# A change to a kernel

A Trainium2 kernel in raw Bass. Each change is traced through the code before it is run; then its result is given, and at the end why.

## The inputs

From the reference program:

~~~python
D_MODEL = 1024
BATCH = 1
SEQ = 256
DEPTH = 2
CHUNK = 64
Q_BLOCK = 128
ROPE_THETA = 10000.0
EPS = 1e-6
A_HEADS = 4
A_HEAD_DIM = 64
A_V_DIM = 2 * A_HEAD_DIM
B_HEADS = 8
B_KV_HEADS = 2
B_HEAD_DIM = 64
WINDOW = 128
WINDOW_CHUNKS = WINDOW // CHUNK
A_Q = A_HEADS * 2 * A_HEAD_DIM
A_K = A_HEADS * 2 * A_HEAD_DIM
A_V = A_HEADS * A_V_DIM
B_Q = B_HEADS * B_HEAD_DIM
B_K = B_KV_HEADS * B_HEAD_DIM
B_V = B_KV_HEADS * B_HEAD_DIM
L0_IN = A_Q + A_K + A_V + B_Q + B_K + B_V
L0_OUT = A_V + B_Q
L0_SPLIT = (A_Q, A_Q + A_K, A_Q + A_K + A_V, A_Q + A_K + A_V + B_Q,
            A_Q + A_K + A_V + B_Q + B_K)
C_HEADS = 16
C_Q_RANK = 256
C_KV_RANK = 128
C_NOPE = 64
C_ROPE = 32
C_V = 64
C_QK = C_NOPE + C_ROPE
C_IN = C_Q_RANK + C_KV_RANK + C_ROPE
C_OUT = C_HEADS * C_V
D_FF = 2816
N_EXPERTS = 8
TOP_K = 2
D_FF_EXPERT = 3584
kernel_name = "hybrid_diff_swa_mla_moe_trunk"
_drawn_inputs = setup_inputs
def setup_inputs(seed: int = 0) -> dict:
    key = jax.random.key(seed)
    ks = jax.random.split(key, 32)
    def w(k, shape, fan_in):
        return jax.random.normal(k, shape, jnp.float32) * fan_in ** -0.5
    def gain(k, n):
        return 1.0 + 0.05 * jax.random.normal(k, (n,), jnp.float32)
    return {
        "x": jax.random.normal(ks[0], (BATCH, SEQ, D_MODEL), jnp.float32),
        "l0_norm_attn": gain(ks[1], D_MODEL),
        "l0_w_in": w(ks[2], (D_MODEL, L0_IN), D_MODEL),
        "l0_a_q_norm": gain(ks[3], A_HEAD_DIM),
        "l0_a_k_norm": gain(ks[4], A_HEAD_DIM),
        "l0_a_lambda": 0.1 * jax.random.normal(ks[5], (4, A_HEAD_DIM), jnp.float32),
        "l0_a_subln": gain(ks[6], A_V_DIM),
        "l0_b_q_norm": gain(ks[7], B_HEAD_DIM),
        "l0_b_k_norm": gain(ks[8], B_HEAD_DIM),
        "l0_b_sinks": 0.5 * jax.random.normal(ks[9], (B_HEADS,), jnp.float32),
        "l0_w_out": w(ks[10], (L0_OUT, D_MODEL), L0_OUT),
        "l0_norm_ffn": gain(ks[11], D_MODEL),
        "l0_ffn_w_gu": w(ks[12], (D_MODEL, 2 * D_FF), D_MODEL),
        "l0_ffn_w_down": w(ks[13], (D_FF, D_MODEL), D_FF),
        "l1_norm_attn": gain(ks[14], D_MODEL),
        "l1_c_w_in": w(ks[15], (D_MODEL, C_IN), D_MODEL),
        "l1_c_q_lora_norm": gain(ks[16], C_Q_RANK),
        "l1_c_kv_lora_norm": gain(ks[17], C_KV_RANK),
        "l1_c_w_uq": w(ks[18], (C_Q_RANK, C_HEADS * C_QK), C_Q_RANK),
        "l1_c_w_ukv": w(ks[19], (C_KV_RANK, C_HEADS * (C_NOPE + C_V)), C_KV_RANK),
        "l1_c_q_norm": gain(ks[20], C_QK),
        "l1_c_k_norm": gain(ks[21], C_QK),
        "l1_c_w_out": w(ks[22], (C_OUT, D_MODEL), C_OUT),
        "l1_norm_ffn": gain(ks[23], D_MODEL),
        "l1_router": w(ks[24], (D_MODEL, N_EXPERTS), D_MODEL),
        "l1_exp_w_gu": w(ks[25], (N_EXPERTS, D_MODEL, 2 * D_FF_EXPERT), D_MODEL),
        "l1_exp_w_down": w(ks[26], (N_EXPERTS, D_FF_EXPERT, D_MODEL), D_FF_EXPERT),
    }
def setup_inputs(seed=0):
    import zlib
    import numpy as np
    out = dict(_drawn_inputs(seed))
    spreads = {}
    factors = {'l0_b_q_norm': 4.691,
     'l0_b_k_norm': 4.711,
     'l0_b_sinks': 8.0,
     'l1_c_q_lora_norm': 3.955,
     'l1_c_kv_lora_norm': 3.08,
     'l1_c_q_norm': 8.0,
     'l1_c_k_norm': 4.146}
    for name, (base, spread) in spreads.items():
        noise = np.random.default_rng([zlib.crc32(name.encode()), seed]).standard_normal(out[name].shape)
        drawn = base * np.exp(spread * noise) if base else spread * noise
        out[name] = __import__('jax').numpy.asarray(drawn.astype(out[name].dtype))
    for name, factor in factors.items():
        out[name] = (out[name] * factor).astype(out[name].dtype)
    return out
~~~

## The kernel

This version passes the check below. Parts that the changes do not touch are left out, as marked.

~~~python
import math
import numpy as np
import concourse.bass as bass
from concourse import mybir
from contextlib import ExitStack
P = 128
D = 1024
SEQ = 256
NT = SEQ // P
KC = D // P
CHUNK = 64
EPS = 1e-6
A_HEADS, A_MAPS, HD, A_VD = 4, 2, 64, 128
B_HEADS, B_KV = 8, 2
ZA_Q, ZA_K, ZA_V = 0, 512, 1024
ZB_Q, ZB_K, ZB_V = 1536, 2048, 2176
L0_IN = 2304
N_QK_A, N_QK_B = 16, 10
C_HEADS, C_NOPE, C_ROPE, C_V = 16, 64, 32, 64
C_QK = C_NOPE + C_ROPE
# ... lines 21 to 26 left out
COLS = 512
RING = 6
SLOTS = 3
PIECE = 2048
def dense_pieces(name, rows, cols, order=None):
    out = []
    for n in order or range(-(-cols // COLS)):
        w = min(COLS, cols - n * COLS)
        step = min(rows // P, PIECE // w)
# ... lines 36 to 44 stand in the diff
IN1 = dense_pieces("w_in1", D, C_IN)
UQ = dense_pieces("w_uq", C_QR, C_HEADS * C_QK)
UKV = [("w_ukv", 0, 0, 1, 2048)]
OUT1 = dense_pieces("w_out1", D, D)
# ... lines 49 to 54 left out
        for kind in ("ffn_g", "ffn_u"):
# ... lines 56 to 75 left out
NU = len(EXP)
# ... lines 77 to 105 left out
SPLIT_BLOCKS = len(BLOCK0) - 2
# ... lines 107 to 119 left out
    return max(i0 for i0 in GATHERS if i0 <= i)
# ... lines 121 to 128 left out
    return uses[-1] if uses else None
def scatters_before(p, i):
    if p == 0:
        return 4 * sum(at < i for at in SCATTER_AT) + (4 if i > NE else 0)
# ... lines 133 to 142 stand in the diff
LO_AHEAD = {"AB": {2: (0, 0), 3: (0, 1)}, "C": {4: (0, 0), 5: (0, 1)}}
LO_LATE = {"AB": ((1, 0), (1, 1)), "C": ((1, 0), (1, 1))}
U0 = len(STREAM)
SLAB_HOMES = 15
# ... lines 147 to 156 left out
PLACE_AT = [(FREE_HOME, 2), (14, 1), (RING_PAIRS[0], 2), (15, 2), (17, 1), (RING_PAIRS[1], 2)]
# ... lines 158 to 160 left out
assert sum(n for _, n in PLACE_AT) == HOMES + len(EARLY) + 1
# ... lines 162 to 169 left out
        for q, (_, n) in enumerate(PLACE_AT):
# ... lines 171 to 175 left out
TRANSFERS = transfers()
TRANSFER_OF = [j for j, (_, m0, m1) in enumerate(TRANSFERS) for _ in range(m0, m1)]
assert len(TRANSFER_OF) == NE * NU
def home_of(m):
    q, m0, _ = TRANSFERS[TRANSFER_OF[m]]
# ... lines 181 to 198 left out
X_NORM0, X_MERGE0, X_NORM1 = 0, 4, 8
# ... lines 200 to 208 left out
def piece_halves(u):
    name, _, c0, c1, w = STREAM[u]
# ... lines 211 to 225 left out
R_NORM0, R_QK0, R_SUB, R_NORM1, R_NORM2, R_LORA, R_KQ1, R_NORM3 = 0, 2, 10, 12, 14, 16, 18, 22
R_COLS = [1, 1] + [n for n in IN0_HEADS for _ in range(NT)] + [4, 4, 1, 1, 1, 1, 2, 2, 16, 16, 16, 16, 1, 1]
R_OFF = [sum(R_COLS[:i]) for i in range(len(R_COLS))]
def build(nc, A):
    f32, f32r, i32 = mybir.dt.float32, mybir.dt.float32r, mybir.dt.int32
    ALU, ACT, AX = mybir.AluOpType, mybir.ActivationFunctionType, mybir.AxisListType
    ctx = ExitStack()
    with ctx:
# ... lines 234 to 253 left out
        ident = sb("ident", [P, P])
        stat = sb("stat", [P, sum(R_COLS)])
# ... lines 256 to 311 left out
        qkT0 = arena2[:, 0:13 * SEQ].rearrange("p (s n) -> p s n", s=13)
# ... lines 313 to 332 left out
        sq = arena3[:, 0:1024]
# ... lines 334 to 353 left out
        tab0 = tabs[:, 0:1024].rearrange("p (k t c d) -> p k t c d", k=4, t=NT, c=2)
        tab1 = [o.rearrange("p (t c) -> p t c", t=NT) for o in (misc[:, 0:128], tabs[:, 0:128])]
        PS = ctx.enter_context(nc.psum_tensor("PS", [P, 8, COLS], f32))
        def bank(b):
            return PS[:, b, :]
# ... lines 359 to 372 left out
        used = sem("pieces_used")
# ... lines 374 to 378 left out
        squared = sem("squared")
# ... lines 380 to 392 left out
        evacuated = sem("evacuated")
        qk_normed = sem("qk_normed")
        qk_transposed = sem("qk_transposed")
        qkT_ready = sem("qkT_ready")
        scored = sem("scored")
        first_tile = sem("first_tile_done")
        qkT_copied = sem("qkT_copied")
# ... lines 400 to 458 left out
        def _(sp):
# ... lines 460 to 521 left out
            def main_pass():
                e, at = 0, 0
                freed = [None] * PLACES
                for q, m0, m1 in TRANSFERS:
                    k, count = PLACE_AT[q]
                    tables = k == SLAB_HOMES and freed[q] is None
# ... lines 528 to 573 left out
        def _(pool):
            steps = [0]
            def link(ins):
                steps[0] += 1
                ins.then_inc(pool_step, 1)
                pool.wait_ge(pool_step, steps[0])
# ... lines 580 to 617 left out
            for t in range(NT):
                pool.wait_ge(evacuated, 11 + t)
                pool.wait_ge(squared, 17 + t)
# ... lines 621 to 634 left out
            pool.wait_ge(qk_normed, 6)
# ... lines 636 to 640 left out
            pool.tensor_tensor(zt[:, :, C_NOPE:], zt[:, :, C_NOPE:], tmp, ALU.add).then_inc(last_rotated, 1)
# ... lines 642 to 648 left out
        def _(a):
            steps = [0]
            def link(ins):
                steps[0] += 1
                ins.then_inc(act_step, 1)
                a.wait_ge(act_step, steps[0])
            def split_part(u, k):
                if k == 0:
                    a.wait_ge(ring_loaded[u % RING], 16 * (u // RING + 1))
                    if u >= SLOTS:
                        a.wait_ge(used, u - SLOTS + 1)
                halves = piece_halves(u)
                for o0, o1, g in halves[k]:
                    hi, src = w_hi[:, u % SLOTS, o0:o1], ring[:, ring_slot(u), o0:o1]
# ... lines 663 to 670 left out
            def split_ahead(u):
                v = u + SLOTS
                if v < U0:
                    split_piece(v, piece_floats(STREAM[v]))
            def after(u, task=None):
                if task is not None:
                    a.wait_ge(used, u + 1)
                    task()
                split_ahead(u)
            def split_bank(i, dst, src):
                a.wait_ge(transposed, i + 1)
                a.activation(dst, src, ACT.Copy).then_inc(hi_split, 1)
# ... lines 683 to 686 left out
                for c in range(4 * g, 4 * g + 4):
                    ins = a.activation(hT_hi[:, c, t * P:(t + 1) * P], bank(b)[:, (c % 4) * P:(c % 4 + 1) * P], ACT.Copy,
                                       scale=gains[:, c:c + 1])
                ins.then_inc(hi_split, 1)
# ... lines 691 to 697 stand in the diff
                    a.wait_ge(bias_ready, s0 // 2 + i + 1)
                    if kind == "C" and i == 3:
                        a.wait_ge(last_rotated, 1)
                    elif kind == "C" and i == 5:
                        a.wait_ge(qk_transposed, 24)
                    elif i >= 2 and not (kind == "C" and i == 2):
                        a.wait_ge(probs_transposed, s0 + (4 if kind == "C" and i == 4 else 2 * i - 2))
                        if kind == "C" and i > 5:
                            a.wait_ge(probs_summed, i - 5)
                    sm = small[kind][:, i % (2 if kind == "AB" else 4), :]
                    for s in range(2):
# ... lines 709 to 711 left out
                        for m in range(2):
                            o, c = 2 * m + s, 4 * j + 2 * s + m
                            ins = a.activation(probs_of(kind, i)[:, s, m, :], scores_of(kind, i)[:, m, s, :], ACT.Exp,
                                               bias=sm[:, 4 + o:5 + o], scale=q_scale[:, 0, t, c:c + 1],
                                               accum_out=sm[:, 8 + o:9 + o] if kind == "AB" or t == 0 else None)
                        ins.then_inc(exp_done, 1)
                def copy_probs(j):
                    t, p = j // 8, j % 8
                    nb = (t + 1) * (1 if kind == "AB" and p < 4 else 2)
                    a.wait_ge(probs_transposed, s0 + j + 1)
                    if j >= 2:
                        a.wait_ge(pv_done, s0 + j - 1)
# ... lines 724 to 726 left out
                    if kind == "AB" and p == 5 and t == 0:
                        a.wait_ge(pv_done, s0 + 8 * t + 4)
# ... lines 729 to 732 left out
                        ins.then_inc(squared, 1)
# ... lines 734 to 736 left out
                def steps_of_heads():
# ... lines 738 to 754 left out
                    split_part(ahead[0] + SLOTS, 1)
# ... lines 756 to 758 left out
                    split_part(ahead[1] + SLOTS, 0)
                    split_part(ahead[1] + SLOTS, 1)
                    copies(7)
                exps(0)
# ... lines 763 to 769 stand in the diff
                        exps(j + 2)
                    if j in HI_AHEAD[kind]:
                        i, k = HI_AHEAD[kind][j]
                        split_part(ahead[i] + SLOTS, k)
# ... lines 774 to 779 left out
                if kind == "C":
                    split_ahead(ahead[2])
            a.dma_start(ident[:, :], A["ident"]).then_inc(ident_loaded, 16)
# ... lines 783 to 797 left out
            def evacuate(dst, b, scale):
                a.activation(dst, b, ACT.Copy, scale=scale).then_inc(evacuated, 1)
            for i, (_, n, c0, c1, w) in enumerate(IN0):
                def task():
                    q = IN0_ORDER.index(n)
                    for t in range(NT):
                        if q == 0:
                            a.wait_ge(rstd_ready, R_NORM0 + t + 1)
                        dst, src = z[:, t, n * COLS:n * COLS + w], bank((4 + 2 * q + t) % 8)[:, 0:w]
                        if n * COLS == ZB_Q:
                            dst = dst.rearrange("p (s m d) -> p m s d", s=4, m=2)
                            src = src.rearrange("p (m s d) -> p m s d", s=4, m=2)
                        evacuate(dst, src, stat[:, R_OFF[R_NORM0 + t]:R_OFF[R_NORM0 + t] + 1])
                    if q < 4:
                        a.wait_ge(evacuated, 2 * q + 2)
                        for t in range(NT):
# ... lines 814 to 827 stand in the diff
                        a.wait_ge(lam_exp, 1)
# ... lines 829 to 835 stand in the diff
                    split_ahead(i)
            def copy_heads(i, dst, b):
# ... lines 838 to 849 stand in the diff
            split_half(X_NORM1, 0, 0, 2)
            split_half(X_NORM1 + 1, 1, 0, 3)
            split_ahead(f0 - 2)
            split_half(X_NORM1 + 2, 0, 1, 2)
# ... lines 854 to 857 left out
            split_ahead(f0 - 1)
            for i, (name, k, c0, c1, w) in enumerate(FFN):
# ... lines 860 to 890 left out
            for t in range(NT):
                if t == 0:
                    a.wait_ge(first_tile, F_IN1)
                else:
                    a.wait_ge(used, first(IN1) + len(IN1))
# ... lines 896 to 900 left out
                a.wait_ge(evacuated, 11 + t)
                o = R_OFF[R_LORA + t]
                for c0, c1, acc in ((0, C_QR, stat[:, o:o + 1]), (C_QR, C_QR + C_KVR, stat[:, o + 1:o + 2]),
                                    (C_QR + C_KVR, C_IN, k_rope[:, t, 64:65])):
                    ins = a.activation(hflat[:, C_IN * t + c0:C_IN * t + c1], z1[:, t, c0:c1], ACT.Square,
                                       accum_out=acc)
                ins.then_inc(squared, 1)
                split_ahead(first(IN1) + t)
            for t in range(NT):
# ... lines 910 to 912 left out
                else:
                    a.wait_ge(used, first(UKV) + 1)
                kb = k1[:, t, :].rearrange("p (s n) -> p s n", n=C_QK)
                o = R_OFF[R_LORA + t]
                for n in range(4):
                    src = bank(4 * t + n).rearrange("p (s n) -> p s n", n=C_NOPE + C_V)
                    a.activation(kb[:, 4 * n:4 * n + 4, 0:C_NOPE], src[:, :, 0:C_NOPE], ACT.Copy,
                                 scale=stat[:, o + 1:o + 2]).then_inc(k_ready, 1)
# ... lines 921 to 923 left out
                a.activation(k_sq.rearrange("p (s n) -> p s n", n=C_NOPE), kb[:, :, 0:C_NOPE], ACT.Square)\
                    .then_inc(squared, 1)
                if t == 0:
                    split_ahead(first(UKV))
            def query_copies(t):
# ... lines 929 to 931 left out
                else:
                    a.wait_ge(used, first(UQ) + len(UQ))
                o = R_OFF[R_LORA + t]
                for n in range(3):
                    a.activation(q1[t][:, n * COLS:(n + 1) * COLS], bank(4 * t + n), ACT.Copy,
                                 scale=stat[:, o:o + 1]).then_inc(q_evac, 1)
            def query_squares(t):
# ... lines 939 to 941 left out
                a.activation(q_sq[t], q1[t].rearrange("p (b n) -> p b n", b=2), ACT.Square).then_inc(q_squared, 1)
            def last_values():
                vb = v1[:, 1, :].rearrange("p (s n) -> p s n", n=C_V)
                o = R_OFF[R_LORA + 1]
                for n in range(4):
                    src = bank(4 + n).rearrange("p (s n) -> p s n", n=C_NOPE + C_V)
# ... lines 948 to 950 left out
            def transposed_heads(t, q, groups):
                for g in groups:
                    src = bank(HEAD_BANKS[t, q][g])[0:C_QK, :].rearrange("p (s n) -> p s n", s=4)
                    a.wait_ge(qk_transposed, 8 + 8 * t + 4 * q + g + 1)
                    a.activation((kT1, qT1)[q][0:C_QK, 4 * g:4 * g + 4, t * P:(t + 1) * P], src, ACT.Copy,
                                 scale=gains[0:C_QK, G_QK:G_QK + 1] if q else 1.0).then_inc(qkT_ready, 1)
# ... lines 957 to 1085 left out
        def _(v):
            steps = [0]
            def link(ins):
                steps[0] += 1
                ins.then_inc(dve_step, 1)
                v.wait_ge(dve_step, steps[0])
            def split_part(u, k):
                halves = piece_halves(u)
                v.wait_ge(hi_ready, 2 * u + (k + 1 if len(halves) == 2 else 2))
                for o0, o1, g in halves[k]:
                    lo, src = w_lo[:, u % SLOTS, o0:o1], ring[:, ring_slot(u), o0:o1]
# ... lines 1097 to 1106 left out
            def split_ahead(u):
                w = u + SLOTS
                if w < U0:
                    split_piece(w, piece_floats(STREAM[w]))
# ... lines 1111 to 1132 left out
            def norm_mean(r, nsq, t):
                v.wait_ge(squared, nsq + t + 1)
                mean_square(r + t, 1.0 / D)
            def rotate(zt, nh, width, lead, half, cos, sin, between=None):
                s = zt.rearrange("p (s n) -> p s n", n=width)
                tmp = rope_tmp[:, 0:nh * 2 * half].rearrange("p (s n) -> p s n", n=2 * half)
                link(v.tensor_tensor(tmp[:, :, 0:half], s[:, :, lead + half:lead + 2 * half],
                                     bc(sin[:, 0:half], 1, nh), ALU.mult))
                link(v.tensor_tensor(tmp[:, :, half:2 * half], s[:, :, lead:lead + half],
                                     bc(sin[:, half:2 * half], 1, nh), ALU.mult))
                if between:
                    between()
                link(v.tensor_tensor(s[:, :, lead:], s[:, :, lead:], bc(cos, 1, nh), ALU.mult))
                return v.tensor_tensor(s[:, :, lead:], s[:, :, lead:], tmp, ALU.add)
            def query_scale(t, c0, r, nh, scale):
                s = stat[:, R_OFF[r]:R_OFF[r] + nh]
                link(v.tensor_scalar(q_scale[:, 0, t, c0:c0 + nh], s, scale, None, ALU.mult))
                link(v.tensor_scalar(q_scale[:, 1, t, c0:c0 + nh], s, -scale, None, ALU.mult))
            def attention(s0, kind, ahead, i0):
                def front(i):
# ... lines 1153 to 1157 left out
                    v.wait_ge(scored, s0 // 2 + i + 1)
                    ins = v.memset(sc[0:CHUNK, :, :, nk - CHUNK:nk], NEG)
                    if kind == "AB" and j >= 2:
# ... lines 1161 to 1167 left out
                        v.wait_ge(bias_ready, s0 // 2 + i + 1)
# ... lines 1169 to 1176 left out
                def back(i):
# ... lines 1178 to 1181 left out
                    v.wait_ge(exp_done, s0 + 2 * i + 2)
                    if kind == "C":
                        if t == 1:
                            v.tensor_reduce(fields[:, 2], probs_of(kind, i).rearrange("p s m n -> p m s n"),
                                            AX.X, ALU.add).then_inc(probs_summed, 1)
# ... lines 1187 to 1192 left out
                    else:
# ... lines 1194 to 1196 left out
                        for s in range(2):
                            p0, p1 = probs[:, i % 2, s, 0, 0:nk], probs[:, i % 2, s, 1, 0:nk]
                            v.scalar_tensor_tensor(out=p0, in0=p1, scalar=sm[:, 28 + s:29 + s], in1=p0,
                                                   op0=ALU.mult, op1=ALU.add).then_inc(probs_ready, 1)
# ... lines 1201 to 1204 left out
                def sub_mean(t):
                    v.wait_ge(squared, 11 + t)
                    v.wait_ge(sums_kept, 2 * t + 2)
                    sub = stat[:, R_OFF[R_SUB + t]:R_OFF[R_SUB + t] + A_HEADS]
                    v.scalar_tensor_tensor(out=sub, in0=sub, scalar=1.0 / A_VD, in1=rinv[:, t, 8:8 + A_HEADS],
                                           op0=ALU.mult, op1=ALU.add).then_inc(ms_ready, 1)
                def final(t, g):
                    v.wait_ge(pv_done, s0 + 8 * t + 4 * g + 4)
# ... lines 1213 to 1247 left out
                if kind == "C":
                    first_steps()
                else:
                    front(0)
# ... lines 1252 to 1257 stand in the diff
                        split_half(i0, 0, 0, 5)
                    if j in LO_AHEAD[kind]:
                        i, k = LO_AHEAD[kind][j]
                        split_part(ahead[i] + SLOTS, k)
                    if kind == "AB" and j + 2 < 8:
                        front(j + 2)
                    if kind == "AB" and j == 5:
                        split_half(i0, 0, 0, 5)
                    if kind == "AB" and j == 6:
                        v.wait_ge(pv_done, s0 + 12)
# ... lines 1268 to 1270 left out
                        v.tensor_reduce(stat[:, o:o + A_HEADS], h[:, 1, 512:1024].rearrange("p (s n) -> p s n", n=A_VD),
                                        AX.X, ALU.add).then_inc(squared, 1)
# ... lines 1273 to 1285 left out
            def add_residual(t, n, b):
                xs = x[:, t, n * COLS:(n + 1) * COLS]
                v.tensor_tensor(xs, xs, b, ALU.add).then_inc(x_updated, 1)
            def residual(pieces, k, between):
                u0 = first(pieces)
                v.wait_ge(early_out, 1 if pieces is OUT0 else 2)
# ... lines 1292 to 1297 left out
                v.wait_ge(used, u0 + len(pieces))
# ... lines 1299 to 1304 left out
                split_piece(u, piece_floats(STREAM[u]))
            gained_half(0, 1, 1)
            gained_half(1, 1, 3)
            split_ahead(0)
# ... lines 1309 to 1315 stand in the diff
                link(v.tensor_tensor(gains[:, G_QK:G_QK + 1], gains[:, G_QK:G_QK + 1], gains[:, G_QK + 1:G_QK + 2], ALU.mult))
                link(v.tensor_scalar(sinks[:, 1, :], sinks[:, 0, :], -1.0, None, ALU.mult))
                v.wait_ge(padded, 1)
                link(v.tensor_tensor(rw_gained[:, :, 0:NE], rw, bc(gains[:, G_MOE:G_MOE + KC], 2, NE), ALU.mult))
                v.wait_ge(tab_in, 16 * 2)
                link(v.tensor_tensor(rope_tmp[:, 0:HD], raw_lam[:, 0, :], raw_lam[:, 1, :], ALU.mult))
                link(v.tensor_tensor(rope_tmp[:, HD:2 * HD], raw_lam[:, 2, :], raw_lam[:, 3, :], ALU.mult))
                v.tensor_reduce(lam[:, 0:2], rope_tmp[:, 0:2 * HD].rearrange("p (k n) -> p k n", k=2), AX.X, ALU.add)\
                    .then_inc(lam_exp, 1)
                v.wait_ge(lam_exp, 1)
                v.wait_ge(tabs_built, 1)
            def chunk_heads(t, q):
                n = IN0_ORDER[q]
                return z[:, t, n * COLS:n * COLS + IN0_HEADS[q] * HD]
# ... lines 1330 to 1372 stand in the diff
            attention(0, "AB", range(len(IN0) - LATE, len(IN0)), X_MERGE0)
            f0 = first(FFN)
            def halves1():
                split_half(X_NORM1, 0, 0, 2)
                split_half(X_NORM1 + 1, 1, 0, 3)
            residual(OUT0, F_OUT0, halves1)
            split_ahead(f0 - 2)
# ... lines 1380 to 1384 left out
            def silu_gate(k, t, w):
                v.wait_ge(sig_ready, 2 * k + t + 1)
                v.scalar_tensor_tensor(out=act[:, t, 0:w], in0=sig[:, t, 0:w], scalar=1.0, in1=bank(t)[:, 0:w],
                                       op0=ALU.add, op1=ALU.mult).then_inc(silu_step, 1)
# ... lines 1389 to 1392 left out
            for i, (name, k, c0, c1, w) in enumerate(FFN):
# ... lines 1394 to 1400 left out
                def first_silus():
                    v.wait_ge(first_tile, F_UP)
                    silu_up(k, 0, w)
                    v.wait_ge(used, f0 + i + 1)
# ... lines 1405 to 1426 left out
            def add_ffn(t, n):
                if t + n < 2:
                    v.wait_ge(first_tile, F_FFN + 2 * t + n)
                else:
                    v.wait_ge(used, f0 + len(FFN))
# ... lines 1432 to 1445 left out
            for t in range(NT):
# ... lines 1447 to 1449 left out
                v.wait_ge(squared, 17 + t)
# ... lines 1451 to 1456 left out
            def key_sums(t):
                r = R_KQ1 + t
                s = stat[:, R_OFF[r]:R_OFF[r] + C_HEADS]
                v.wait_ge(squared, 19 + t)
                v.wait_ge(key_rotated, t + 1)
                link(v.tensor_reduce(s, k_sq.rearrange("p (s n) -> p s n", n=C_NOPE), AX.X, ALU.add))
                v.tensor_scalar(s, s, k_rope[:, t, 64:65], 1.0 / C_QK, ALU.add, ALU.mult).then_inc(ms_ready, 1)
            def key_heads(t):
# ... lines 1465 to 1469 left out
                v.tensor_tensor(kb[:, :, C_NOPE:], bc(k_rope[:, t, 0:C_ROPE], 1, C_HEADS), bc(s, 2, C_ROPE), ALU.mult)\
                    .then_inc(qk_normed, 1)
            def values(t):
                vb = v1[:, t, :].rearrange("p (s n) -> p s n", n=C_V)
                o = R_OFF[R_LORA + t]
                for n in range(4):
                    src = bank(4 * t + n).rearrange("p (s n) -> p s n", n=C_NOPE + C_V)
# ... lines 1477 to 1486 left out
            def query_heads(t, between):
# ... lines 1488 to 1490 left out
                return rotated.then_inc(qk_normed, 1)
            def transposed_heads(t, q, g):
                src = bank(HEAD_BANKS[t, q][g])[0:C_QK, :].rearrange("p (s n) -> p s n", s=4)
                dst = (kT1, qT1)[q][0:C_QK, 4 * g:4 * g + 4, t * P:(t + 1) * P]
# ... lines 1495 to 1724 left out
            with v.If(most > 0):
                for p in range(1, PASSES):
# ... lines 1727 to 1732 left out
                    else:
                        v.tensor_scalar(sorted_slot, sorted_slot, -float(CAP), None, ALU.add).then_inc(router_step, 1)
# ... lines 1735 to 1741 left out
        def _(pe):
# ... lines 1743 to 1746 left out
            def keep_clock(b, n):
                for _ in range(n):
                    pe.matmul(bank(b), hT_hi[:, 0, 0:P], hT_hi[:, 0:2, :].rearrange("p c n -> p (c n)"),
                              start=True, stop=True)
            def idle_clock(b, n, w=COLS):
                for _ in range(n):
                    pe.matmul(bank(b)[:, 0:w], idle[:, 0:P], idle[:, 0:w], start=True, stop=True)
            def transpose_half(src, t, g, b):
                for c in range(4):
                    cc = 4 * g + c
                    ins = pe.transpose(bank(b)[:, c * P:(c + 1) * P], src[:, t, cc * P:(cc + 1) * P], ident[:, :])
# ... lines 1758 to 1766 stand in the diff
                    ins.then_inc(used, 1)
            def piece_products(u, t, out):
                return chunk_products(u, t, out, STREAM[u][2], STREAM[u][3])
            def chunk_products(u, t, out, k0, k1):
                c0, w = STREAM[u][2], STREAM[u][4]
                s = u % SLOTS
                for c in range(k0, k1):
                    o = (c - c0) * w
# ... lines 1775 to 1778 left out
            def attention(s0, kind, pieces, i0, heads=None):
                m0, u0 = s0 // 4, first(pieces)
                def scores(i):
                    t = i // 4
                    nk = P * (t + 1)
                    if kind == "C" and i < 3:
                        pe.wait_ge(qkT_ready, 8 + i)
                    elif kind == "C" and i == 3:
                        pe.wait_ge(qkT_copied, 6)
                    elif kind == "C" and i < 6:
                        pe.wait_ge(qkT_ready, 9 + i)
# ... lines 1790 to 1795 stand in the diff
                            if kind == "AB":
                                r = slice(m * HD, (m + 1) * HD)
                                q = qkT0[r, p if p < 4 else 8 + p - 4, t * P:(t + 1) * P]
                                kk = qkT0[r, 4 + p if p < 4 else 12, 0:nk]
# ... lines 1800 to 1804 left out
                def transposes(i):
# ... lines 1806 to 1809 left out
                    else:
                        pe.wait_ge(exp_done, s0 + i + 1)
                    if i >= 2:
                        pe.wait_ge(probsT_ready, s0 + i - 1)
                    elif kind == "C":
                        pe.wait_ge(qkT_ready, 11 + i)
                    for m in range(maps):
                        for b in range(t + 1):
                            j = m * (t + 1) + b
                            ins = pe.transpose(bank(2 + i % 2)[:, j * P:(j + 1) * P],
                                               probs_of(kind, i // 2)[:, i % 2, m, b * P:(b + 1) * P], ident[:, :])
                    ins.then_inc(probs_transposed, 1)
# ... lines 1822 to 1827 stand in the diff
                        pe.wait_ge(merged, m0 + 1)
                    if i == 12 and kind == "AB":
                        pe.wait_ge(lo_split, i0 + 1)
                    maps = 1 if kind == "AB" and p < 4 else 2
                    for m in range(maps):
                        if kind == "AB" and p < 4:
                            out = bank(4)[:, p * P:(p + 1) * P]
                            col, w = ZA_V + p * A_VD, A_VD
                        elif kind == "AB":
# ... lines 1837 to 1854 left out
                def first_steps():
# ... lines 1856 to 1859 left out
                    pe.wait_ge(exp_done, s0 + 4)
# ... lines 1861 to 1867 left out
                    pe.wait_ge(exp_done, s0 + 8)
                    heads(1, 1, range(2, 4))
                    outputs(2)
                    step(3)
                    scores(5)
                    outputs(3)
                scores(0)
# ... lines 1875 to 1880 stand in the diff
                    if kind == "C":
                        step(i)
                    if i + 2 < 8:
                        scores(i + 2)
                    if kind == "AB":
                        step(i)
                    if i == 5:
                        pe.wait_ge(exp_done, s0 + 14)
                        transpose_half(h, 0, 1, 1)
                        for _ in range(FILL_LATE[kind]):
# ... lines 1891 to 1917 left out
            def bank0(n, t):
                return bank((4 + 2 * IN0_ORDER.index(n) + t) % 8)
            def ready0(i, n, c0, t):
                k = 2 * IN0_ORDER.index(n) + t
                if k < NT:
# ... lines 1923 to 1943 stand in the diff
                    transpose_half(x, t, 0, banks[t])
            def rest_of_out(pieces, i0, updated, banks):
                u0 = first(pieces)
                for i in range(2):
                    pe.wait_ge(lo_split, i0 + 3 + i)
                    piece_products(u0 + i, 1, bank(6)).then_inc(used, 1)
                piece_products(u0 + 2, 0, bank(1))
                piece_products(u0 + 2, 1, bank(7)).then_inc(used, 1)
                first_halves(updated, banks)
                piece_products(u0 + 3, 0, bank(1)).then_inc(first_tile, 1)
                piece_products(u0 + 3, 1, bank(7)).then_inc(used, 1)
# ... lines 1955 to 1965 left out
            for i, (name, k, c0, c1, w) in enumerate(FFN):
# ... lines 1967 to 2007 left out
                ins.then_inc(used, 1)
# ... lines 2009 to 2020 left out
            piece_products(u + 1, 0, bank(4)[:, 0:C_IN]).then_inc(first_tile, 1)
            pe.wait_ge(lo_split, X_NORM2 + 3)
            piece_products(u, 1, bank(5)[:, 0:C_IN]).then_inc(used, 1)
            def transpose_lora(t):
                pe.wait_ge(evacuated, 11 + t)
# ... lines 2026 to 2030 left out
            piece_products(u + 1, 1, bank(5)[:, 0:C_IN]).then_inc(used, 1)
            u = first(UKV)
            for t in range(NT):
# ... lines 2034 to 2044 left out
                ins.then_inc((first_tile, used)[t], 1)
            for t in range(NT):
                pe.wait_ge((v_copied, v_ready)[t], 1)
                for n in range(len(UQ)):
# ... lines 2049 to 2055 left out
                    if t:
                        ins.then_inc(used, 1)
                    elif n == len(UQ) - 1:
                        ins.then_inc(first_tile, 1)
            def transpose_heads1(t, q, groups=range(4)):
                src = q1[t] if q else k1[:, t, :]
# ... lines 2062 to 2154 left out
            def transpose_scatters():
                pe.wait_ge(onehot_ready, MARKS + NT)
                for b in range(6):
                    s0, s1 = BLOCK0[b], BLOCK0[b + 1]
                    for t in range(NT):
                        o = 256 * (b % 2) + P * t
                        src = packed[:, t, s0:s1] if b < SPLIT_BLOCKS else last_gated[:, t, :]
# ... lines 2162 to 2164 left out
                for b in range(SPLIT_BLOCKS):
                    s0, s1 = BLOCK0[b], BLOCK0[b + 1]
# ... lines 2167 to 2181 left out
            def expert(p, i, e, ng, last):
# ... lines 2183 to 2191 left out
                for n, (kind, k, c) in enumerate(EXP):
# ... lines 2193 to 2208 left out
                    if p == 0:
                        q, m0, _ = TRANSFERS[TRANSFER_OF[i * NU + n]]
# ... lines 2211 to 2300 left out
def dense_tiles(inputs):
    src = {"w_in0": "l0_w_in", "w_out0": "l0_w_out", "w_in1": "l1_c_w_in", "w_uq": "l1_c_w_uq", "w_ukv": "l1_c_w_ukv",
           "w_out1": "l1_c_w_out", "ffn_g": "l0_ffn_w_gu", "ffn_u": "l0_ffn_w_gu", "ffn_d": "l0_ffn_w_down"}
    tiles = np.zeros((U0, P, PIECE), np.float32)
    for u, piece in enumerate(STREAM):
        name, n, c0, c1, w = piece
# ... lines 2307 to 2336 left out
    for n, (kind, k, c) in enumerate(EXP):
# ... lines 2338 to 2376 left out
~~~

## The check

Each version is built for the chip and then run in the instruction-level simulator with its race detector on. The run must end, and the outputs must be finite and agree with the reference within bounds. A version can fail by a data race, a semaphore race, a deadlock, NaN or inf, wrong values, a read of memory that it has not written, or a refusal by the build. The simulator fills memory that was never written with NaN and refuses most reads of bytes that still belong to an earlier tile.

## Change 1, to the kernel above

~~~diff
--- before.py
+++ after.py
@@ -36,9 +36,9 @@
         for c in range(0, rows // P, step):
             out.append((name, n, c, c + step, w))
     return out
-IN0_ORDER = (3, 4, 0, 1, 2)
+IN0_ORDER = (0, 1, 3, 4, 2)
 LATE = SLOTS
-IN0_HEADS = (8, 2, 8, 8)
+IN0_HEADS = (8, 8, 8, 2)
 IN0 = dense_pieces("w_in0", D, L0_IN, IN0_ORDER)
 IN0 = [("w_in0", IN0_ORDER[0], c0, c1, COLS) for c0, c1 in ((0, 1), (1, 2), (2, 4), (4, 6), (6, 8))] + IN0[2:]
 OUT0 = dense_pieces("w_out0", D, D)
@@ -133,10 +133,11 @@
     return 4 * len(SCATTER_AT) + 4 + 4 * (NE + 1) * (p - 1) + 4 * i
 STREAM = IN0 + OUT0 + FFN + IN1 + UKV + UQ + OUT1
 FILL_LATE = {"AB": 3, "C": 0}
-FILL = {"AB": (9, 3, 3, 3, 7), "C": (0, 0, 0, 0, 1)}
+FILL = {"AB": (3, 3, 3, 3, 7), "C": (0, 0, 0, 0, 1)}
 SCAT_BANKS = (3, 4, 5, 7)
 ADD_BANKS = (3, 4, 5, 7)
 LAST_BANKS = (0, 1, 2, 6)
+SECOND_MAP = ((0, 2, 2, 0), (0, 3, 3, 0), (1, 3, 3, P), (1, 2, 4, 0))
 HEAD_BANKS = {(0, 0): (0, 1, 2, 3), (0, 1): (4, 5, 6, 7), (1, 0): (2, 3, 4, 5), (1, 1): (0, 1, 6, 7)}
 SLAB = 1152
 HI_AHEAD = {"AB": {}, "C": {}}
@@ -691,7 +692,7 @@
             def norm_square(r, t, out):
                 a.activation(out, x[:, t, :], ACT.Square,
                              accum_out=stat[:, R_OFF[r + t]:R_OFF[r + t] + 1]).then_inc(squared, 1)
-            def attention(s0, kind, ahead, i0):
+            def attention(s0, kind, ahead, i0, values_in=None):
                 def exps(i):
                     t, j = i // 4, i % 4
                     nk = P * (t + 1)
@@ -763,7 +764,9 @@
                 if kind == "C":
                     steps_of_heads()
                 else:
+                    values_in()
                     exps(1)
+                    split_ahead(len(IN0) - 1)
                 for j in range(8 if kind == "C" else 0, 8):
                     copies(j)
                     if j + 2 < 8:
@@ -814,14 +817,6 @@
                             if q:
                                 a.wait_ge(ms_ready, R_QK0 + 2 * (q - 1) + t + 1)
                             m = IN0_HEADS[q] * HD
-                            if q == 3:
-                                for k in range(IN0_HEADS[q]):
-                                    c, o = k * HD, R_OFF[R_QK0 + 2 * q + t] + k
-                                    ins = a.activation(sq[:, t * COLS + c:t * COLS + c + HD],
-                                                       z[:, t, n * COLS + c:n * COLS + c + HD], ACT.Square,
-                                                       accum_out=stat[:, o:o + 1])
-                                ins.then_inc(squared, 1)
-                                continue
                             a.activation(sq[:, t * COLS:t * COLS + m], z[:, t, n * COLS:n * COLS + m], ACT.Square)\
                                 .then_inc(squared, 1)
                     if q == 1:
@@ -829,7 +824,7 @@
                         a.activation(lam[:, 2:4], lam[:, 0:2], ACT.Exp).then_inc(lam_exp, 1)
                 if 1 < i < len(IN0) - LATE:
                     split_ahead(i)
-                if c1 == KC:
+                if c1 == KC and i < len(IN0) - 1:
                     a.wait_ge(used, i + 1)
                     task()
                 if len(IN0) - LATE <= i < len(IN0) - 1:
@@ -838,12 +833,14 @@
                 a.wait_ge(qk_transposed, i + 1)
                 a.activation(dst, b, ACT.Copy).then_inc(qkT_ready, 1)
             for t in range(NT):
-                for g in range(0, 4, 2):
-                    copy_heads(4 * t + g, qkT0[:, 4 * g:4 * g + 4, t * P:(t + 1) * P],
-                               bank(4 * t + g).rearrange("p (s n) -> p s n", s=4))
-            split_ahead(len(IN0) - 1)
+                for g in range(2):
+                    copy_heads(2 * t + g, qkT0[:, 4 * g:4 * g + 4, t * P:(t + 1) * P],
+                               bank(2 * t + g).rearrange("p (s n) -> p s n", s=4))
+            def last_values0():
+                a.wait_ge(used, len(IN0))
+                task()
             a.wait_ge(tabs_built, 1)
-            attention(0, "AB", range(len(IN0) - LATE, len(IN0)), X_MERGE0)
+            attention(0, "AB", range(len(IN0) - LATE, len(IN0)), X_MERGE0, last_values0)
             for i in range(len(OUT0) - 2):
                 after(first(OUT0) + i)
             f0 = first(FFN)
@@ -1252,6 +1249,8 @@
                     front(1)
                 for j in range(4 if kind == "C" else 0, 8):
                     back(j)
+                    if kind == "AB" and j == 0:
+                        second_map_heads()
                     if kind == "C" and j + 2 < 8:
                         front(j + 2)
                     if kind == "C" and j == 5:
@@ -1309,7 +1308,6 @@
             split_ahead(1)
             for t in range(NT):
                 norm_mean(R_NORM0, 0, t)
-            tables = (2, 3, 0, 1)
             def early_values():
                 v.wait_ge(early_loaded, 16)
                 link(v.tensor_scalar(gains[:, G_SUB:G_SUB + 1], gains[:, G_SUB:G_SUB + 1], 1.0 - LAM_INIT, None, ALU.mult))
@@ -1330,43 +1328,37 @@
             for i, (_, n, c0, c1, w) in enumerate(IN0):
                 def task():
                     q = IN0_ORDER.index(n)
-                    if q == 4:
-                        return
                     nh = IN0_HEADS[q]
                     if q == 0:
                         early_values()
                     for t in range(NT):
                         r = R_QK0 + 2 * q + t
                         v.wait_ge(squared, 3 + 2 * q + t)
-                        if q < 3:
-                            link(v.tensor_reduce(stat[:, R_OFF[r]:R_OFF[r] + nh],
-                                                 sq[:, t * COLS:t * COLS + nh * HD].rearrange("p (s n) -> p s n", n=HD),
-                                                 AX.X, ALU.add))
+                        link(v.tensor_reduce(stat[:, R_OFF[r]:R_OFF[r] + nh],
+                                             sq[:, t * COLS:t * COLS + nh * HD].rearrange("p (s n) -> p s n", n=HD),
+                                             AX.X, ALU.add))
                         mean_square(r, 1.0 / HD)
                     for t in range(NT):
                         r = R_QK0 + 2 * q + t
-                        link(rotate(chunk_heads(t, q), nh, HD, 0, HD // 2, tab0[:, tables[q], t, 0, :],
-                                    tab0[:, tables[q], t, 1, :]))
+                        link(rotate(chunk_heads(t, q), nh, HD, 0, HD // 2, tab0[:, q, t, 0, :], tab0[:, q, t, 1, :]))
                         v.wait_ge(rstd_ready, r + 1)
                         if q in (1, 3):
                             s = chunk_heads(t, q).rearrange("p (s n) -> p s n", n=HD)
                             v.tensor_tensor(s, s, bc(stat[:, R_OFF[r]:R_OFF[r] + nh], 2, HD), ALU.mult)\
                                 .then_inc(qk_normed, 1)
                         else:
-                            query_scale(t, 8 if q == 0 else 0, r, nh, HD ** -0.5)
+                            query_scale(t, 8 if q == 2 else 0, r, nh, HD ** -0.5)
                 if 1 < i < len(IN0) - LATE:
                     split_ahead(i)
-                if c1 == KC:
+                if c1 == KC and i < len(IN0) - 1:
                     v.wait_ge(used, i + 1)
                     task()
-            def copy_heads(i, dst, b):
-                v.wait_ge(qk_transposed, i + 1)
-                v.tensor_copy(dst, b).then_inc(qkT_copied, 1)
-            for t in range(NT):
-                for g in range(1, 4, 2):
+            def second_map_heads():
+                for k, (t, g, b, o) in enumerate(SECOND_MAP):
                     m = min(4, 13 - 4 * g)
-                    copy_heads(4 * t + g, qkT0[:, 4 * g:4 * g + m, t * P:(t + 1) * P],
-                               bank(4 * t + g)[:, 0:m * P].rearrange("p (s n) -> p s n", s=m))
+                    v.wait_ge(qk_transposed, 5 + k)
+                    v.tensor_copy(qkT0[:, 4 * g:4 * g + m, t * P:(t + 1) * P],
+                                  bank(b)[:, o:o + m * P].rearrange("p (s n) -> p s n", s=m)).then_inc(qkT_copied, 1)
             v.wait_ge(lam_exp, 2)
             link(v.tensor_tensor(lam[:, 4:5], lam[:, 3:4], lam[:, 2:3], ALU.subtract))
             link(v.tensor_scalar(lam[:, 4:5], lam[:, 4:5], -LAM_INIT, None, ALU.add))
@@ -1758,9 +1750,9 @@
                 ins.then_inc(transposed, 1)
             def piece_wait(u, o):
                 pe.wait_ge(lo_ready, half_of(u, o))
-            def project(pieces, bank_of, ready):
+            def project(pieces, bank_of, ready, count=None):
                 u0 = first(pieces)
-                for i, (_, n, c0, c1, w) in enumerate(pieces):
+                for i, (_, n, c0, c1, w) in enumerate(pieces[:count]):
                     for t in range(NT):
                         ready(i, n, c0, t)
                         ins = piece_products(u0 + i, t, bank_of(n, t)[:, 0:w])
@@ -1790,6 +1782,10 @@
                         pe.wait_ge(qkT_copied, 5 + i)
                     elif i >= 2:
                         pe.wait_ge(exp_done, s0 + 2 * i - 2)
+                    if kind == "AB" and i in (0, 4):
+                        pe.wait_ge(qkT_ready, 2 + i // 2)
+                    elif kind == "AB" and i in (2, 6):
+                        pe.wait_ge(qkT_copied, 1 + i // 2)
                     for s in range(2):
                         p = 2 * (i % 4) + s
                         for m in range(2):
@@ -1822,6 +1818,9 @@
                 def values(i):
                     t, p = i // 8, i % 8
                     pe.wait_ge(probsT_ready, s0 + i + 1)
+                    if kind == "AB" and i == 0:
+                        pe.wait_ge(qkT_copied, 4)
+                        pe.wait_ge(evacuated, 10)
                     if kind == "C" and i == 0:
                         pe.wait_ge(qkT_copied, 8)
                     if i == 8:
@@ -1875,6 +1874,9 @@
                 scores(1)
                 if kind == "C":
                     first_steps()
+                else:
+                    heads()
+                    pe.wait_ge(qkT_copied, 3)
                 for i in range(4 if kind == "C" else 0, 8):
                     if i < len(FILL[kind]):
                         keep_clock(2, FILL[kind][i])
@@ -1923,21 +1925,28 @@
                     pe.wait_ge(lo_split, X_NORM0 + t + 1 + (2 if c0 >= KC // 2 else 0))
                 if k >= 8 and c0 == 0:
                     pe.wait_ge(evacuated, k - 7)
-            project(IN0, bank0, ready0)
-            pe.wait_ge(evacuated, 10)
+            def transpose_heads0(t, g, b, o):
+                for j in range(4 * g, min(4 * g + 4, 13)):
+                    c = j * P if j < 8 else ZB_Q + (j - 8) * P
+                    ins = pe.transpose(bank(b)[:, o + (j % 4) * P:o + (j % 4 + 1) * P], z[:, t, c:c + P], ident[:, :])
+                ins.then_inc(qk_transposed, 1)
+            def last_values0():
+                u = len(IN0) - 1
+                piece_products(u, 1, bank0(2, 1)).then_inc(used, 1)
+                pe.wait_ge(qk_normed, 4)
+                pe.wait_ge(qkT_ready, 4)
+                for t, g, b, o in SECOND_MAP:
+                    if b == 4:
+                        pe.wait_ge(evacuated, 9)
+                    transpose_heads0(t, g, b, o)
+            project(IN0, bank0, ready0, len(IN0) - 1)
+            pe.wait_ge(evacuated, 8)
             for t in range(NT):
-                pe.wait_ge(qk_normed, 3 + t)
-                for g in range(4):
-                    for j in range(4 * g, min(4 * g + 4, 13)):
-                        if j < 8:
-                            src = z[:, t, j * P:(j + 1) * P]
-                        else:
-                            src = z[:, t, ZB_Q + (j - 8) * P:ZB_Q + (j - 7) * P]
-                        ins = pe.transpose(bank(4 * t + g)[:, (j % 4) * P:(j % 4 + 1) * P], src, ident[:, :])
-                    ins.then_inc(qk_transposed, 1)
-            pe.wait_ge(qkT_ready, 4)
-            pe.wait_ge(qkT_copied, 4)
-            attention(0, "AB", OUT0, X_MERGE0)
+                pe.wait_ge(qk_normed, 1 + t)
+                for g in range(2):
+                    transpose_heads0(t, g, 2 * t + g, 0)
+            piece_products(len(IN0) - 1, 0, bank0(2, 0))
+            attention(0, "AB", OUT0, X_MERGE0, last_values0)
             def first_halves(updated, banks):
                 for t in range(NT):
                     pe.wait_ge(x_updated, updated + t)
~~~

### Trace

1. Hunks in order.
- `IN0_ORDER` becomes (0,1,3,4,2), `IN0_HEADS` (8,8,8,2): q0 = A queries, q1 = A keys, q2 = B queries, q3 = B keys, q4 = A values.
- `FILL["AB"][0]` 9 to 3 (bank 2); new `SECOND_MAP`, banks 2, 3, 3, 4.
- ACT `attention` gains `values_in`, called after `exps(0)`; `split_ahead(len(IN0)-1)` moves after `exps(1)`.
- ACT: per-head squares for q3 removed; the q4 task is deferred; `copy_heads` reads banks 0..3, `qkT_ready` 1..4.
- DVE: `second_map_heads()` after `back(0)`; `tables` dropped; reduce for all q; `qkT_copied` 1..4 from banks 2, 3, 3, 4.
- PE: `project` takes `count`; new waits in `scores` and `values`; `heads()` after `scores(1)`; transposes split; last piece split by tile.

2. Pieces. PIECE // 512 = 4, so a 512-wide chunk has 2 pieces; chunk 4 has w = 256 and 1 piece. IN0 = 5 (chunk 0) + 2 (1) + 2 (3) + 1 (4) + 2 (2) = 12. The last piece is u = 11: chunk 2, c0 = 4, c1 = 8. `bank0` gives q0 banks 4,5; q1 6,7; q2 0,1; q3 2,3; q4 4,5. The deferred `task()` closes over n = 2, w = 512, the loop's last values, so q = 4 as intended. On DVE the guard `i < len(IN0) - 1` keeps `IN0_HEADS[4]` from being indexed.

3. Indices. `tab0[:, q]` for q = 0..3 maps A queries 0, A keys 1, B queries 2, B keys 3, identical to the old `tables` per chunk (old q0 = B queries, table 2). `query_scale` offset 8 still goes to B queries. `qk_normed` counts: q1 gives 1, 2 (A keys), q3 gives 3, 4. The query rotations of q0 are linked before q1 on DVE, so `wait_ge(qk_normed, 1 + t)` covers columns 0..1023 of tile t. `qk_normed` 4 covers q2 and q3.

4. `sq` reuse. ACT square q waits `ms_ready` of q-1 for the same t; DVE's linked reduce precedes `mean_square`. q3 now writes 128 columns and DVE reduces 2 heads after `squared` 9+t. The increment count is unchanged at 8. The removed block held no wait of its own.

5. First transposes into banks 0..3. Those banks held q2 and q3 products; `pe.wait_ge(evacuated, 8)` covers both. Piece 11's `ready0` is skipped: at k = 8, 9 with c0 = 4 neither printed wait applies (k < NT false, c0 == 0 false). Banks 4, 5 were cleared for piece 10 by `evacuated` 1, 2. The weight wait inside `chunk_products` is left out. Bank 4 gets its last products before `attention`, bank 5 in `last_values0`, which increments `used` to 12; the Trainium skill (TensorE: Matmul & The Clock Gate) states matmuls end in program order, so this one increment covers bank 4 too. ACT `last_values0` waits `used` 12, evacuates banks 4, 5: `evacuated` 9, 10.

6. Do `scores(0)` and `scores(1)` overwrite something unread? `scores(0)` waits `qkT_ready` 2: banks 0, 1 copied, slots 0..7 of tile 0 ready. `scores(1)` follows with no new wait. `scores_of` is left out; the transposes use banks 2, 3 and the values banks 4, 5. If scores took banks 2, 3 or 4, 5 here they would clash, but the printed lines do not show this. `scores(4)` waits `qkT_ready` 4, tile 1.

7. Second transposes. Entries: k0 tile 0, g 2, bank 2 columns 0..511; k1 tile 0, g 3, m = 1, bank 3 columns 0..127; k2 tile 1, g 3, bank 3 columns 128..255; k3 tile 1, g 2, bank 4. `qkT_ready` 4 frees banks 2, 3; `evacuated` 9 frees bank 4. `qk_transposed` runs 5, 6, 7, 8, matching `5 + k`.

8. Does bank 3 see two engines at once? PE issues k1, increments `qk_transposed` to 6, then issues k2 into bank 3 columns 128..255 with no wait between them: the only wait in the loop is `if b == 4`. DVE waits `qk_transposed` 6 for k1 and copies `bank(3)[:, 0:128]`. Nothing makes that read wait for 7, and nothing holds the k2 write until `qkT_copied` 2. Both cover all 128 partitions. Could an earlier DVE wait imply k2 is done? `back(0)` waits `exp_done` 2, from `exps(0)`, which depends on `scores(0)`, issued before `heads()`. The printed `probs_ready` increments need nothing later from PE. k0 waits only 5. No printed chain orders them. The Trainium skill (PSUM — Partial Sum Buffer) states that a TensorE write and a VectorE read of one bank and quadrant collide even at disjoint columns. This is an unordered bank conflict. In timing, DVE may arrive late, after `exps(0)`, while k2 is one short transpose, so actual overlap is not certain; the missing order is.

9. After `heads()`: `pe.wait_ge(qkT_copied, 3)` frees banks 2 and 3 before `keep_clock(2, ...)` and `transposes(0)`, `transposes(1)`. `values(0)` waits `qkT_copied` 4 before writing bank 4, and `evacuated` 10 before reading the A values in z. `scores(2)` needs k0, k1 (wait 2); `scores(6)` waits 4, covering slot 12 of both tiles. These close.

10. Deadlock? PE `heads()` needs `evacuated` 9; ACT reaches it after `exps(0)`, which needs `bias_ready` 1 from DVE `front(0)`, which needs `scored` 1, already issued. DVE `front(1)` needs `scored` 2, issued before `heads()`. `used` 12 is issued at the top of `heads()`. DVE k3 waits 8, reachable once ACT has evacuated bank 4. `exps(1)` needs `front(1)` only. `split_ahead(11)` splits piece 14 and needs `used` 12, met. PE's wait for `qkT_copied` 3 needs `back(0)`, needing `exp_done` 2, met. No cycle among the printed waits.

11. Semaphore ordering. `qkT_ready` has only ACT increments here and `qkT_copied` only DVE, with totals 4 and 4 as before, so the layer-1 constants hold. `evacuated` stays ACT-only, 10 by the end. ACT evacuating bank 5 while PE writes bank 4 touches different banks. The new copies out of PSUM are fp32 reads on DVE or ACT, legal.

12. Weighing. The one fault shown by the printed lines is bank 3: DVE's copy of columns 0..127 after `qk_transposed` 6 is unordered with PE's transpose into columns 128..255. It is present in the wait structure on every schedule. The doubt is whether the detector judges by bank or by bytes, which the Trainium skill does not say; by bytes the two ranges are disjoint and the version would pass. The forecast is a data race by PSUM bank conflict.

Verdict before the run: it fails with a data race (chance of passing: 36 in 100).

### Result

The version failed with a data race.

~~~text
PsumBankConflict: PSUM bank conflict (core 0): DVE READ(PS) and the earlier PE WRITE(PS) both use PSUM bank 3, partitions 0-31, and nothing orders them: the earlier instruction is PE instruction #292 and engine DVE is only synchronized with PE instructions through #291.
Prior Instruction I-7979 :  PE Matmult out=[dt.float32@PS_set+1664:[[4096, 128], [1, 128]]] in=[dt.float32@ident_set:[[128, 128], [1, 128]], dt.float32@arena_set+5664:[[17696, 128], [1, 128]]] start_tensor_calc=True stop_tensor_calc=True is_transpose=True tile_size=(128, 128) tile_position=(0, 0)  update:S[qk_transposed]++1
Current Instruction I-5179 : DVE TensorCopy wait:S[qk_transposed]>=6 out=[dt.float32@arena_set+9504:[[17696, 128], [1, 128]]] in=[dt.float32@PS_set+1536:[[4096, 128], [1, 128]]]  update:S[qkT_copied]++1
~~~

## Trying a fix

Step 8 found it. The PE write at PS+1664 is entry k2 (1536 + 128), #292; the DVE read at PS+1536 is k1, whose wait for 6 reaches only #291. The copy must wait for both bank-3 transposes, hence `qk_transposed` 7; no other pair shares a bank.

~~~diff
--- before.py
+++ after.py
@@ -1357,5 +1357,5 @@
                 for k, (t, g, b, o) in enumerate(SECOND_MAP):
                     m = min(4, 13 - 4 * g)
-                    v.wait_ge(qk_transposed, 5 + k)
+                    v.wait_ge(qk_transposed, (5, 7, 7, 8)[k])
                     v.tensor_copy(qkT0[:, 4 * g:4 * g + m, t * P:(t + 1) * P],
                                   bank(b)[:, o:o + m * P].rearrange("p (s n) -> p s n", s=m)).then_inc(qkT_copied, 1)
~~~

With the wait at 7, k2's write precedes both DVE reads of bank 3. PE reaches k2 without waiting on `qkT_copied`, so no cycle forms, and the counts stay 8 and 4. Bank 4 is guarded by `evacuated` 9, and banks 2 and 3 are freed by `qkT_copied` 3. The risk is a second fault behind the first, likely in left-out score banks or split lines; nothing printed shows one. Chance of passing: 82 in 100.

The patched version passed the check.

The run confirms that the later wait orders both bank 3 transposes before the first copy out of bank 3; the patched version was not run on a chip. It cures the fault: copy k1 can no longer overlap transpose k2. "The copy must wait for both" is too strong: a PE wait for `qkT_copied` 2 before k2 would also order them. The named risk in left-out lines was a guess; no fault showed there.

## Why change 1 failed

The deciding rule is per bank and 32-partition quadrant, not per byte: the Trainium skill (PSUM — Partial Sum Buffer) states that a TensorE write and a VectorE read collide even at disjoint columns. Before the change each group had its own `bank(4 * t + g)`, eight groups in eight banks.

On a chip, by that page, an overlap raises `PSUM_COLLISION` (status 1004) and corrupts the read; whether the two overlap in time there is not run.

The trace in hindsight. Step 8 decided it: it set the wait at 6 against the second bank 3 transpose and applied the bank rule.

The message settles step 12's doubt: the detector judges by bank and partitions, not by bytes, so the disjoint columns do not make the version pass. The patched version changes only that wait, so in the simulator the open points of step 5 (the weight wait in `chunk_products`) and step 6 (the banks of `scores_of`), both resting on left-out lines, showed no fault. Step 10 also rested on left-out lines, for where `bias_ready` and `scored` are incremented.

To carry over. When a change packs two PE outputs into one PSUM bank at different columns, check that each reader's semaphore count covers the last PE write into that bank and quadrant that does not itself wait for the read, not only the write of the columns it reads.
